# A change to a kernel

A Trainium2 kernel in Tile. Each change is traced through the code before it is run; then its result is given, and at the end why.

## The inputs

From the reference program:

~~~python
D_MODEL = 1024
BATCH = 1
SEQ = 512
DEPTH = 1
CHUNK = 64
Q_BLOCK = 128
HEAD_DIM = 64
N_HEADS_SB = 8
N_HEADS_FOX = 8
D_SB = N_HEADS_SB * HEAD_DIM
D_FOX = N_HEADS_FOX * HEAD_DIM
N_BRANCH = 2
IN_SIZES = (D_SB, D_SB, D_SB, D_SB,
            D_FOX, D_FOX, D_FOX, D_FOX,
            N_HEADS_FOX,
            N_BRANCH * D_MODEL)
D_IN = sum(IN_SIZES)
EPS = 1e-6
NEG_BIG = -1e30
N_MEM = 256
MIX_WIDTH = D_MODEL
DA_WIDTH = MIX_WIDTH // 2
CV_WIDTH = MIX_WIDTH - DA_WIDTH
DA_HEADS = 4
DA_VDIM = DA_WIDTH // DA_HEADS
DA_QKDIM = DA_VDIM // 2
ROT_DIM = DA_QKDIM // 4
ROPE_THETA = 500000.0
CV_KERNEL = 31
X_HEADS = 4
X_HEAD_DIM = D_MODEL // X_HEADS
D_FF = 2816
FFN_KERNEL = 3
Q_COLS = DA_HEADS * 2 * DA_QKDIM
K_COLS = DA_HEADS * 2 * DA_QKDIM
V_COLS = DA_HEADS * DA_VDIM
CV_COLS = 2 * CV_WIDTH
IN_COLS = Q_COLS + K_COLS + V_COLS + CV_COLS
_drawn_inputs = setup_inputs
def setup_inputs(seed=0):
    out = dict(first_inputs(seed))
    for name, value in second_inputs(seed + 1).items():
        if name != "x":
            out[name + "_2"] = value
    return out
def setup_inputs(seed=0):
    import zlib
    import numpy as np
    out = dict(_drawn_inputs(seed))
    spreads = {}
    factors = {'norm_g': 5.564,
     'b_gate': 8.0,
     'norm_mix_g_2': 3.1,
     'lam_q1_2': 8.0,
     'lam_k1_2': 2.839,
     'subln_g_2': 5.929,
     'cv_dw_b_2': 3.525,
     'cv_ln_g_2': 6.006,
     'cv_ln_b_2': 6.723,
     'norm_cross_g_2': 8.0,
     'norm_mem_g_2': 8.0,
     'norm_ffn_g_2': 3.988,
     'norm_final_g_2': 2.855}
    for name, (base, spread) in spreads.items():
        noise = np.random.default_rng([zlib.crc32(name.encode()), seed]).standard_normal(out[name].shape)
        drawn = base * np.exp(spread * noise) if base else spread * noise
        out[name] = __import__('jax').numpy.asarray(drawn.astype(out[name].dtype))
    for name, factor in factors.items():
        out[name] = (out[name] * factor).astype(out[name].dtype)
    return out
~~~

## The kernel

This version passes the check below. Parts that the changes do not touch are left out, as marked.

~~~python
from contextlib import ExitStack
import concourse.bass as bass
import concourse.tile as tile
from concourse import mybir
from concourse._compat import with_exitstack
F32 = mybir.dt.float32
F32R = mybir.dt.float32r
BF16 = mybir.dt.bfloat16
I32 = mybir.dt.int32
AF = mybir.ActivationFunctionType
ALU = mybir.AluOpType
AX = mybir.AxisListType
PSUM = bass.MemoryType.PSUM
DRAM = bass.MemoryType.DRAM
P = 128
T = 512
NT = 4
D = 1024
KD = 8
NM = 256
NF = 22
EPS = 1e-6
NEG = -1e30
LAM_INIT = 0.2
PI = 3.1415925
C2PI = (6.28125, 0.0019350051879882812, 3.019813448190689e-07)
CV_UNITS = (1, 1, 1, 1)
UNITS = {}
N_UNITS = 0
def _add(name, n):
    global N_UNITS
    UNITS[name] = N_UNITS
    N_UNITS += n
for _name, _n in (
    ("shift", 8), ("scale", 8), ("mgate", 8), ("va", 4), ("za", 4), ("zb", 4), ("qa", 4), ("ka", 4),
    ("wf", 1), ("vb", 4), ("qb", 4), ("kb", 4), ("g", 16), ("osb", 4), ("ofox", 4), ("wout", 8),
    ("u2", 8), ("cd", sum(CV_UNITS)), ("v2", 4), ("q2", 4), ("k2", 4), ("mk", 8), ("mv", 8), ("wo2c", 4), ("wo2a", 4), ("cq", 8), ("co", 8),
    ("up", 44), ("down", 24),
):
    _add(_name, _n)
VEC = {}
N_VEC = 0
def _vadd(name, n):
    global N_VEC
    VEC[name] = (N_VEC, n)
    N_VEC += n
# ... lines 47 to 52 left out
    _vadd(_name, _n)
CST = {"ident": (0, 128), "freq": (128, 8), "msb": (136, 128), "mfox": (264, 128), "sel": (392, 1024)}
N_CST = 1416
START_LO = "DDPPPPPPPP"
N_FRONT = 10
AR_BUFS = 8
SQ_AT = (0, 0, 1, 1, 2, 2, 3, 3)
ADA_LOADS = (2, 2, 2, 2, 2, 2)
ADA_AT = (1, 1, 2, 2, 3, 3, 4, 4, 5, 5, 6, 6, 7, 7, 8, 8)
NORM_AT = 4
H_AT = (6, 6, 7, 7, 8, 8, 9, 9)
SPINS = (0, 2, 2, 2, 2, 3, 3, 3, 3, 3)
B1_LO = "DP"
B2_LO = 24 * "P" + 5 * "DP"
SPIN = (6, 8)
DENSE_LO = "DP"
FFN_LO = "DP"
CONV_POOL = (8, 8, 8, 8)
QK_BUFS = 6
N_ZB = 3
TR_TAG = "pv"
HT_TAG = "z"
CP_BUFS = 5
END_POOL = ((), (2, 5))
END_PAIRS = (0, 2, 4, 6)
CQ_PS = "zlzlllll"
BLOCKS = ("q2:0 q2:1 k2:0 k2:1 u2:0 u2:4 v2:0 v2:1 u2:1 u2:5 cd:0 u2:2 u2:6 cd:1 q2:2 q2:3 k2:2 k2:3 cd:2 u2:3 u2:7 "
          "v2:2 v2:3 cd:3 mv:2 mv:3 mv:4 mv:5 mv:6 mv:7 wo2a:0 wo2a:1 wo2a:2 wo2a:3")
AFTER = {4: "q0", 5: "k0", 6: "s0", 7: "t0 q1", 8: "x0 k1", 9: "v0 s1", 10: "n0 t1", 11: "o0 x1", 12: "v1", 13: "n1",
         14: "o1", 18: "q2", 19: "k2", 20: "s2", 21: "t2 q3", 22: "x2 k3", 23: "v2 s3", 24: "n2 t3", 25: "o2 x3",
         26: "v3", 27: "n3", 28: "o3", 29: "l0 l1", 30: "l2", 31: "l3", 32: "l4"}
BACK_AT = 23
FILL_V, FILL_P = 4, 3
@with_exitstack
def block_kernel(ctx, tc, wts, vec, c_row, lam_v, cst, x_t, mem_t, pos, out):
    nc = tc.nc
    pe, act, dve, pool = nc.tensor, nc.scalar, nc.vector, nc.gpsimd
    def f32(ap):
        return ap.bitcast(F32)
    const = ctx.enter_context(tc.tile_pool(name="const", bufs=1))
    wrp = ctx.enter_context(tc.tile_pool(name="wr", bufs=3))
    whp = ctx.enter_context(tc.tile_pool(name="wh", bufs=3))
    wlp = ctx.enter_context(tc.tile_pool(name="wl", bufs=3))
    hp = ctx.enter_context(tc.tile_pool(name="h", bufs=24))
    smp = ctx.enter_context(tc.tile_pool(name="small", bufs=2))
    dramp = ctx.enter_context(tc.tile_pool(name="dram", bufs=1, space=DRAM))
    ps = ctx.enter_context(tc.tile_pool(name="ps", bufs=1, space=PSUM))
    def ps_lin(n=T):
        return ps.tile([P, n], F32, tag="lin", bufs=3, name="lin")
    def ps_z():
        return psz.tile([P, T], F32, tag="z", bufs=3, name="z")
    def ps_pv():
        return psz.tile([P, T], F32, tag="pv", bufs=1, name="pv")
    def ps_sm():
        return ps.tile([P, T], F32, tag="sm", bufs=1, name="sm")
    def htile(dt=F32R):
        return hp.tile([P, T], dt, tag="h", name="h")
    def mm(o, lhsT, rhs, start, stop):
        pe.matmul(o, lhsT=lhsT, rhs=rhs, start=start, stop=stop, skip_group_check=True)
    def load(i, n=D):
        raw = wrp.tile([P, D], F32, tag="wr", name="wr")
        nc.sync.dma_start(out=raw[:, :n], in_=wts[i, :, :n])
        return raw
    lo_on = {"D": dve, "P": pool}
    lo_seq = ["D", 0]
    def lo_engine():
        lo_seq[1] += 1
        return lo_on[lo_seq[0][lo_seq[1] % len(lo_seq[0])]]
    def split(raw, n=D):
        hi = whp.tile([P, D], F32R, tag="wh", name="wh")
        lo = wlp.tile([P, D], F32R, tag="wl", name="wl")
        act.copy(out=hi[:, :n], in_=raw[:, :n])
        lo_engine().tensor_tensor(out=lo[:, :n], in0=raw[:, :n], in1=f32(hi[:, :n]), op=ALU.subtract)
        return hi, lo
    def unit(name, j, n=D):
        return split(load(UNITS[name] + j, n), n)
    def mm3(o, wh, wl, xh, xl, start, stop):
        mm(o, wh, xh, start, False)
        mm(o, wh, xl, False, False)
        mm(o, wl, xh, False, stop)
    def lin_k(o, w, off, xs, start=True, stop=True):
        wh, wl = w
        n = len(xs)
        for j, (xh, xl) in enumerate(xs):
            c = slice(off + j * P, off + (j + 1) * P)
            mm3(o, wh[:, c], wl[:, c], xh, xl, start and j == 0, stop and j == n - 1)
    def chunk(name, c, xs, ps_=None):
        o = (ps_ or ps_lin)()
        lin_k(o, unit(name, c), 0, xs)
        return o
    def tok(name, xs, parts=(0,), ps_=None):
        banks = {p: [o(), o()] for p, o in zip(parts, ps_ or [ps_lin] * len(parts))}
        for kk in range(2):
            for p in parts:
                wh, wl = unit(name, 2 * p + kk)
                tok_unit(banks[p], wh, wl, kk, xs)
        return [banks[p] for p in parts]
# ... lines 150 to 162 left out
    def split_sb(src, hi=None, lo=None):
        hi = htile() if hi is None else hi
        lo = htile() if lo is None else lo
        act.copy(out=hi, in_=src)
        dve.tensor_tensor(out=lo, in0=src, in1=f32(hi), op=ALU.subtract)
        return hi, lo
    def scaled_split(src, g):
        hi, lo = htile(), htile()
        act.activation(out=hi, in_=src, func=AF.Identity, scale=g)
        dve.scalar_tensor_tensor(out=lo, in0=src, scalar=g, in1=f32(hi), op0=ALU.mult, op1=ALU.subtract)
        return hi, lo
    vecs = const.tile([P, N_VEC], F32, name="vecs")
    idf = const.tile([P, P + 8], F32, name="idf")
    start = ExitStack()
    st = start.enter_context(tc.tile_pool(name="start", bufs=1))
    xt0 = st.tile([P, KD, T], F32, name="xt0")
    def V(name, j=0, n=1):
        o = VEC[name][0] + j
        return vecs[:, o:o + n]
    def C(name):
        o, n = CST[name]
        return csts[:, o:o + n]
    ones = const.tile([P, P], F32, name="ones")
    warm = const.tile([P, 1], F32, name="warm")
    ident = idf[:, :P]
    freq = idf[:, P:]
    identb = const.tile([P, P], BF16, name="identb")
    identr = const.tile([P, P], F32R, name="identr")
    msb = const.tile([P, P], BF16, name="msb")
    mfox = const.tile([P, P], BF16, name="mfox")
    def col_sums(accs, ps_=None):
        o = (ps_ or ps_sm)()
        for a, acc in enumerate(accs):
            for i in range(NT):
                pe.matmul(o[:, a * NT + i:a * NT + i + 1], lhsT=acc[:, i * P:(i + 1) * P],
                          rhs=ones[:, 0:1], start=True, stop=True)
        return o[:, :len(accs) * NT]
    def rsq_v(o, v, eng=dve):
        w = o.shape[1]
        t = smp.tile([P, 16], F32, tag="rq", name="rq")[:, :w]
        act.activation(out=t, in_=v, func=AF.Sqrt)
        dve.reciprocal(out=o, in_=t)
        eng.tensor_tensor(out=t, in0=o, in1=o, op=ALU.mult)
        eng.tensor_tensor(out=t, in0=t, in1=v, op=ALU.mult)
        eng.tensor_scalar(out=t, in0=t, scalar1=-0.5, scalar2=1.5, op0=ALU.mult, op1=ALU.add)
        eng.tensor_tensor(out=o, in0=o, in1=t, op=ALU.mult)
    def rsq_bits(o, v, bank):
        w = o.shape[1]
        y = bank[:, 32:32 + w]
        t, g = (smp.tile([P, 16], F32, tag="rq" + n, name="rq")[:, :w] for n in "tg")
        dve.tensor_scalar(out=y.bitcast(I32), in0=v.bitcast(I32), scalar1=1, scalar2=None,
                          op0=ALU.arith_shift_right)
        dve.tensor_scalar(out=y.bitcast(I32), in0=y.bitcast(I32), scalar1=-1, scalar2=0x5F3759DF,
                          op0=ALU.mult, op1=ALU.add)
        dve.tensor_scalar(out=g, in0=v, scalar1=-0.5, scalar2=None, op0=ALU.mult)
        for n in range(3):
            dve.tensor_tensor(out=t, in0=y, in1=g, op=ALU.mult)
            dve.tensor_tensor(out=t, in0=t, in1=y, op=ALU.mult)
            dve.scalar_tensor_tensor(out=o if n == 2 else y, in0=t, scalar=1.5, in1=y, op0=ALU.add, op1=ALU.mult)
    def rsq(o, src, n, eng=dve):
        v = smp.tile([P, 16], F32, tag="rv", name="rv")[:, :o.shape[1]]
        dve.tensor_scalar(out=v, in0=src, scalar1=1.0 / n, scalar2=EPS, op0=ALU.mult, op1=ALU.add)
        rsq_v(o, v, eng)
    def bcast_split(col, nt=NT, eng=dve):
        ch = smp.tile([P, NT], F32R, tag="bch", name="bch")
        cl = smp.tile([P, NT], F32R, tag="bcl", name="bcl")
        act.copy(out=ch[:, :nt], in_=col)
        eng.tensor_tensor(out=cl[:, :nt], in0=col, in1=f32(ch[:, :nt]), op=ALU.subtract)
        return ch, cl
    def bcast_mm(col, b, nt=NT, eng=dve):
        ch, cl = col if isinstance(col, tuple) else bcast_split(col, nt, eng)
        for i in range(nt):
            o = b[:, i * P:(i + 1) * P]
            mm(o, ch[:, i:i + 1].to_broadcast([P, P]), identr, i == 0, False)
            mm(o, cl[:, i:i + 1].to_broadcast([P, P]), identr, False, i == nt - 1)
    def bcast(col, o, nt=NT, eng=dve, ps_=None):
        b = (ps_ or ps_sm)()
        bcast_mm(col, b, nt, eng)
        act.copy(out=o, in_=b[:, :nt * P])
    def add_squares(acc, src, first, scale=1.0):
        if first:
            act.activation(out=acc, in_=src, func=AF.Square, scale=scale)
        else:
            q = smp.tile([P, T], F32, tag="sq", name="sq")
            act.activation(out=q, in_=src, func=AF.Square, scale=scale)
            pool.tensor_tensor(out=acc, in0=acc, in1=q, op=ALU.add)
    kv_d = dramp.tile([4, P, D], F32, name="kv_d")
    ms_d = dramp.tile([8, P, T], F32, name="ms_d")
    ma_d = dramp.tile([KD, P, T], F32, name="ma_d")
    mrc = const.tile([P, 2], F32, name="mrc")
    mrb = const.tile([P, NM], F32, name="mrb")
    shift = const.tile([P, KD], F32, name="shift")
    gain = const.tile([P, KD], F32, name="gain")
    mgate = const.tile([P, KD], F32, name="mgate")
    stp = start.enter_context(tc.tile_pool(name="stp", bufs=1, space=PSUM))
    cb = stp.tile([P, D], F32, name="cb")
    xrb = stp.tile([P, T], F32, name="xrb")
    idle = stp.tile([P, T], F32, tag="idle", bufs=1, name="idle")
    zeros = st.tile([P, T], BF16, name="zeros")
    spun = [idle]
    def spin(n):
        for _ in range(n):
            pe.matmul(spun[0], lhsT=zeros[:, :P], rhs=zeros, start=True, stop=True, skip_group_check=True)
    crow = st.tile([1, D], F32, name="crow")
    ms, mt, raws = [], [], []
    def memory(j):
        raw = st.tile([P, D], F32, tag="mr", bufs=2, name="mr")
        nc.sync.dma_start(out=raw.rearrange("p (k m) -> p k m", k=4),
                          in_=mem_t.rearrange("(k p) m -> p k m", p=P)[:, 4 * j:4 * j + 4])
        raws.append(raw)
        for a in range(2):
            hi, lo = htile(), htile()
            src = raw[:, a * T:(a + 1) * T]
            for e in range(2):
# ... lines 277 to 282 left out
                ms.append((hi[:, m], lo[:, m]))
            mt.extend((hi, lo))
    def memory_squares():
        for raw in raws:
            act.activation(out=raw, in_=raw, func=AF.Square)
        s = raws[0]
        dve.tensor_tensor(out=s, in0=s, in1=raws[1], op=ALU.add)
        dve.tensor_tensor(out=s[:, :T], in0=s[:, :T], in1=s[:, T:], op=ALU.add)
        dve.tensor_tensor(out=mrb, in0=s[:, :NM], in1=s[:, NM:T], op=ALU.add)
    raw_of, split_of = {}, {}
    def mem_load(n):
        if n < N_FRONT:
            raw_of[n] = load(UNITS["mk"] + n)
    def mem_split(n):
        if n < N_FRONT:
            lo_seq[:] = START_LO[n], -1
            split_of[n] = split(raw_of.pop(n))
            mem_load(n + 3)
# ... lines 301 to 317 left out
        def out_():
            if kk:
                act.copy(out=q, in_=o)
                for i in range(2):
                    nc.gpsimd.dma_start(out=kv_d[2 + i, :, h * 256:(h + 1) * 256], in_=q[:, i * 256:(i + 1) * 256])
        return out_
    def mem_unit(n):
        q = st.tile([P, T], F32, tag="kvo", bufs=3, name="kvo") if n < 8 or n % 2 else None
        w = split_of.pop(n)
        if n >= 8:
            return memory_values(n - 8, w, ms, q)
        o = ps_lin()[:, :NM]
        lin_k(o, w, 0, ms)
        return lambda: (act.copy(out=q[:, :NM], in_=o),
                        nc.gpsimd.dma_start(out=kv_d[n // 4, :, (n % 4) * NM:(n % 4 + 1) * NM], in_=q[:, :NM]))
    mod = st.tile([P, 2 * KD], F32, name="mod")
    xacc = st.tile([P, T], F32, name="xacc")
    gain0 = st.tile([P, KD], F32, name="gain0")
    xrc = st.tile([P, NT], F32, name="xrc")
    ada_raw = []
    def ada_load():
        i = len(ada_raw)
        r = st.tile([P, D], F32, tag="ar", bufs=AR_BUFS, name="ar")
        nc.sync.dma_start(out=r, in_=wts[UNITS[("shift", "scale")[i % 2]] + i // 2])
        ada_raw.append(r)
    def ada(i):
        r, j, m = ada_raw[i], i // 2, mod[:, i:i + 1]
        dve.scalar_tensor_tensor(out=r, in0=r, scalar=1.0, in1=cb, op0=ALU.mult, op1=ALU.mult, accum_out=m)
        if i % 2 == 0:
            act.activation(out=shift[:, j:j + 1], in_=m, func=AF.Identity, bias=V("b_shift", j))
        else:
            act.activation(out=gain[:, j:j + 1], in_=m, func=AF.Identity, scale=V("norm_g", j),
                           bias=gain0[:, j:j + 1])
    def load_x(k):
        nc.sync.dma_start(out=xt0[:, k:k + 2], in_=x_t[k * P:(k + 2) * P].rearrange("(k p) t -> p k t", p=P))
    def squares_x(i):
        if i == 0:
            act.activation(out=xacc, in_=xt0[:, 0], func=AF.Square)
            return
        q = st.tile([P, T], F32, tag="xq", bufs=3, name="xq")
        act.activation(out=q, in_=xt0[:, i], func=AF.Square)
        dve.tensor_tensor(out=xacc, in0=xacc, in1=q, op=ALU.add)
    def token_h(j):
        sh = shift[:, j:j + 1]
        y = stp.tile([P, T], F32, tag="idle", bufs=1, name="y")
        dve.scalar_tensor_tensor(out=y, in0=xt0[:, j], scalar=gain[:, j:j + 1], in1=xrb, op0=ALU.mult, op1=ALU.mult)
        hi, lo = htile(), htile()
        act.activation(out=hi, in_=y, func=AF.Identity, bias=sh)
        hs.append((hi, lo))
        return lambda: dve.scalar_tensor_tensor(out=lo, in0=y, scalar=sh, in1=f32(hi), op0=ALU.add, op1=ALU.subtract)
    hs = []
    E_ = mybir.EngineType
    with tc.manual_schedule(engines={E_.PE, E_.Activation, E_.DVE, E_.Pool, E_.SP}):
        nc.sync.dma_start(out=vecs, in_=vec)
        nc.sync.dma_start(out=idf, in_=cst[:, :P + 8])
        nc.sync.dma_start(out=crow, in_=c_row)
        dve.memset(ones, 1.0)
        dve.memset(zeros, 0.0)
# ... lines 376 to 390 left out
        for _ in range(4):
            ada_load()
        mem_split(0)
        mem_split(1)
        spun[0] = ps_sm()
        rest = []
        for n in range(N_FRONT):
            if n < len(ADA_LOADS):
                for _ in range(ADA_LOADS[n]):
                    ada_load()
            mem_split(n + 2)
            for k in range(KD):
                if SQ_AT[k] == n:
                    squares_x(k)
            out_ = mem_unit(n)
            spin(SPINS[n])
            if n == NORM_AT:
                for i in range(NT):
# ... lines 409 to 423 left out
                    rest.append(token_h(j))
        rest.pop()()
        memory_squares()
    for i, t in enumerate(mt):
        nc.sync.dma_start(out=ms_d[i], in_=f32(t))
    csts = st.tile([P, D], F32, tag="ar", bufs=AR_BUFS, name="csts")
    nc.sync.dma_start(out=csts[:, :CST["sel"][0]], in_=cst[:, :CST["sel"][0]])
    dve.tensor_copy(out=identb, in_=ident)
    dve.tensor_copy(out=msb, in_=C("msb"))
    dve.tensor_copy(out=mfox, in_=C("mfox"))
    start.close()
    psz = ctx.enter_context(tc.tile_pool(name="psz", bufs=1, space=PSUM))
    ROWS = (((0, 0),), ((1, 0), (3, 384)), ((2, 0),))
    BW = (512, 512, 256)
    COLS = (((3, 0),), ((2, 0), (0, 384)), ((1, 0),))
    E, O = slice(0, 64), slice(64, 128)
    class Lows:
        def __init__(self, ap, n=2):
            self.t, self.n = [], 0
            for j in range(n):
                le, lo = (ap.tile([P, T], F32R, name=f"kl{j}{x}") for x in "eo")
                pool.memset(f32(le[O]), 0.0)
                pool.memset(f32(lo[E]), 0.0)
                self.t.append((le, lo))
        def next(self):
            self.n += 1
            return self.t[self.n % len(self.t)]
    def qk_tiles(ap, lows, n=8):
        return [ap.tile([P, T], F32R, tag="qk", bufs=n, name="qk") for _ in range(4)] + [lows.next()]
    def q_stack(o, scale, qe, qo):
        act.activation(out=qe[E], in_=o[E], func=AF.Copy, scale=scale)
        act.activation(out=qo[O], in_=o[O], func=AF.Copy, scale=scale)
        dve.scalar_tensor_tensor(out=qe[O], in0=o[E], scalar=scale, in1=f32(qe[E]), op0=ALU.mult, op1=ALU.subtract)
        dve.scalar_tensor_tensor(out=qo[E], in0=o[O], scalar=scale, in1=f32(qo[O]), op0=ALU.mult, op1=ALU.subtract)
    def k_stack(o, ke, ko, kl):
        act.copy(out=ke[E], in_=o[E])
        act.copy(out=ko[O], in_=o[O])
        nc.sync.dma_start(out=f32(ke[O]), in_=f32(ke[E]))
        nc.sync.dma_start(out=f32(ko[E]), in_=f32(ko[O]))
        dve.tensor_tensor(out=kl[0][E], in0=o[E], in1=f32(ke[E]), op=ALU.subtract)
        dve.tensor_tensor(out=kl[1][O], in0=o[O], in1=f32(ko[O]), op=ALU.subtract)
    def row_scores(zz, i, odd, qkt, mask, first, extra=None):
        qe, qo, ke, ko, kl = qkt
        q, k = (qo, ko) if odd else (qe, ke)
        t = slice(i * P, (i + 1) * P)
        mm(zz, q[:, t], k[:, i * P:], first, False)
        mm(zz, q[:, t], kl[odd][:, i * P:], False, False)
        if extra is not None:
            sel, f = extra
            mm(zz, sel, f[:, i * P:], False, False)
        mm(zz[:, :P], identb, mask, False, True)
    def transposed(pt, ap, ps_=ps_z, order=(0, 1, 2)):
        out_ = {}
        where = {i: (b, o) for b, parts in enumerate(ROWS) for i, o in parts}
        for b in order:
            parts = COLS[b]
# ... lines 480 to 485 left out
            hi = ap.tile([P, BW[b]], F32R, tag=f"th{b}", bufs=1, name="th")
            lo = ap.tile([P, BW[b]], F32R, tag=f"tl{b}", bufs=1, name="tl")
# ... lines 488 to 492 left out
    def p_tiles(ap):
        return [ap.tile([P, BW[b]], F32, tag=f"p{b}", bufs=2, name="p") for b in range(3)]
    b1 = ExitStack()
    b1p = b1.enter_context(tc.tile_pool(name="b1", bufs=1))
    gp = b1.enter_context(tc.tile_pool(name="gp", bufs=1))
    selr = gp.tile([P, 8, P], F32R, name="selr")
    sels = wrp.tile([P, D], F32, tag="wr", name="wr")
    nc.sync.dma_start(out=sels, in_=cst[:, CST["sel"][0]:])
    pool.tensor_scalar(out=selr.rearrange("p a b -> p (a b)"), in0=sels, scalar1=1.0, scalar2=None, op0=ALU.mult)
    at_st = ExitStack()
    ap = at_st.enter_context(tc.tile_pool(name="att", bufs=1))
    lows = Lows(ap)
    mixed = [ps_lin, ps_z]
    def ps_mixed():
        return mixed.pop()()
    def values(name, first=False):
        v = ap.tile([P, NT, 4, 4, 64], F32R, tag="v", name="v")
        if first:
            banks = tok(name, hs, (0, 1), (ps_z, ps_mixed))
        else:
            banks = tok(name, hs, (0,)) + tok(name, hs, (1,))
        for half in range(2):
            for tp, o in enumerate(banks[half]):
                for a in range(2):
                    i = 2 * tp + a
# ... lines 518 to 522 left out
    def silu(name, c):
        o = chunk(name, c, hs)
        t = ap.tile([P, T], F32, tag="zs", bufs=4, name="zs")
        act.activation(out=t, in_=o, func=AF.Sigmoid)
        dve.tensor_tensor(out=t, in0=o, in1=t, op=ALU.mult)
        return t
    def qk(qn, kn, c):
        qe, qo, ke, ko, kl = qkt = qk_tiles(ap, lows)
        q_stack(chunk(qn, c, hs), 0.125, qe, qo)
        k_stack(chunk(kn, c, hs), ke, ko, kl)
        return qkt
    def head_out(v, p, odd, tt, zs):
        pv = ps_pv()
        for c in (3, 2, 1, 0):
            w = (c + 1) * P
            vs = v[:, c, p, 2 * odd:2 * odd + 2].rearrange("p a d -> p (a d)")
            mm(pv[:, :w], vs, tt[c][0], c == 3, False)
            mm(pv[:, :w], vs, tt[c][1], False, c == 0)
        r, x = (O, E) if odd else (E, O)
        y = ap.tile([P, T], F32, tag="y", bufs=2, name="y")
        act.copy(out=y[r], in_=pv[x])
        dve.tensor_tensor(out=y[r], in0=pv[r], in1=y[r], op=ALU.add)
        pool.tensor_tensor(out=zs[r], in0=zs[r], in1=y[r], op=ALU.mult)
    def stick_head(qkt, v, p, odd, zs):
        pt = p_tiles(ap)
        for b, parts in enumerate(ROWS):
# ... lines 549 to 552 left out
            om = ap.tile([P, T], F32, tag="om", bufs=2, name="om")
            act.activation(out=om[:, :w], in_=z[:, :w], func=AF.Sigmoid, scale=-1.0)
            act.activation(out=pt[b], in_=z[:, :w], func=AF.Sigmoid)
            for i, o in parts:
                e = o + T - i * P - 1
                dve.tensor_tensor_scan(out=om[:, o:e], data0=om[:, o:e], data1=om[:, o:e], initial=1.0,
                                       op0=ALU.mult, op1=ALU.bypass)
                (dve if b == 0 else pool).tensor_tensor(out=pt[b][:, o + 1:e + 1], in0=pt[b][:, o + 1:e + 1],
                                                        in1=om[:, o:e], op=ALU.mult)
        head_out(v, p, odd, transposed(pt, ap), zs)
    ya = []
    nxt = qk("qa", "ka", 0)
    for p in range(4):
# ... lines 566 to 573 left out
        if p < 3:
            nxt = qk("qa", "ka", p + 1)
    o = ps_sm()
    for i in range(2):
        mm(o[:, i:i + 1], mrb[:, i * P:(i + 1) * P], ones[:, 0:1], True, True)
    rsq(mrc, o[:, :2], D)
    bcast(mrc, mrb, 2)
    lamt = smp.tile([P, T], F32, tag="sq", name="lamt")
    nc.sync.dma_start(out=lamt[:, :256], in_=lam_v)
    lv = lamt[:, :256].rearrange("p (a b d) -> p a b d", a=2, b=2)
    lw = lamt[:, 256:384].rearrange("p (a d) -> p a d", a=2)
    dve.tensor_tensor(out=lw, in0=lv[:, :, 0], in1=lv[:, :, 1], op=ALU.mult)
    lams = smp.tile([P, 2], F32, tag="nm2", bufs=4, name="lams")
    dve.tensor_reduce(out=lams, in_=lw, axis=AX.X, op=ALU.add)
    act.activation(out=lams, in_=lams, func=AF.Exp)
    nlam = const.tile([P, 1], F32, name="nlam")
    dve.tensor_tensor(out=nlam, in0=lams[:, 1:2], in1=lams[:, 0:1], op=ALU.subtract)
    dve.tensor_scalar(out=nlam, in0=nlam, scalar1=-LAM_INIT, scalar2=None, op0=ALU.add)
    posi = smp.tile([P, NT], I32, tag="posi", bufs=1, name="posi")
    nc.sync.dma_start(out=posi, in_=pos)
    posf = smp.tile([P, NT], F32, tag="posf", bufs=1, name="posf")
    dve.tensor_copy(out=posf, in_=posi)
    ang = smp.tile([P, NT, 8], F32, tag="ang", bufs=1, name="ang")
    rk = smp.tile([P, NT, 8], F32, tag="rk", bufs=1, name="rk")
    rkh = smp.tile([P, NT, 8], F32, tag="rkh", bufs=1, name="rkh")
    cosb = const.tile([P, NT, 8], F32, name="cosb")
    sinb = const.tile([P, NT, 8], F32, name="sinb")
    for i in range(NT):
        dve.tensor_scalar(out=ang[:, i], in0=freq, scalar1=posf[:, i:i + 1], scalar2=None, op0=ALU.mult)
    MAGIC = 12582912.0
    def ts(o, i, a, op):
        dve.tensor_scalar(out=o, in0=i, scalar1=a, scalar2=None, op0=op)
# ... lines 606 to 622 left out
    ft = gp.tile([P, T], F32, tag="f", bufs=3, name="ft")
    fm = gp.tile([P, T], F32, tag="f", bufs=3, name="fm")
    nF = gp.tile([P, T], F32R, name="nF")
# ... lines 626 to 633 left out
    fh = gp.tile([P, T], F32R, tag="f", bufs=3, name="fh")
# ... lines 635 to 638 left out
    def gate_chunk(c):
        o = chunk("g", c, hs)
        t = gp.tile([P, T], F32, tag="gt", bufs=8, name="gt")
        act.activation(out=t, in_=o, func=AF.Sigmoid, bias=V("b_gate", c))
        return t
    g0 = []
    def gate_ada(q):
        acc = gp.tile([P, 256], F32, tag="acc", bufs=2, name="acc")
        for kk in range(2):
            r = load(UNITS["mgate"] + 2 * q + kk)
            for j in range(4):
                k = 4 * kk + j
                w = r[:, j * 256:(j + 1) * 256]
                if k == 0:
                    dve.tensor_scalar(out=acc, in0=w, scalar1=V("c", k), scalar2=None, op0=ALU.mult)
                else:
                    dve.scalar_tensor_tensor(out=acc, in0=w, scalar=V("c", k), in1=acc, op0=ALU.mult, op1=ALU.add)
        o = ps_sm()
        for a in range(2):
            mm(o[:, a:a + 1], acc[:, a * P:(a + 1) * P], ones[:, 0:1], True, True)
        dve.tensor_tensor(out=mgate[:, 2 * q:2 * q + 2], in0=o[:, :2], in1=V("b_mgate", 2 * q, 2), op=ALU.add)
    def first_branch(j):
        w = unit("osb", j)
        for b in range(2):
            o = ps_lin()
            lin_k(o, w, b * 512, ya)
            c = 2 * j + b
            dve.tensor_tensor(out=g0[c], in0=o, in1=g0[c], op=ALU.mult)
            nc.sync.dma_start(out=ma_d[c], in_=g0[c])
    def fox_head(qkt, v, p, odd, zs):
        pt = p_tiles(ap)
        for b, parts in enumerate(ROWS):
# ... lines 671 to 674 left out
            for i, o in parts:
                zz = z[:, o:o + T - i * P]
                pp = pt[b][:, o:o + T - i * P]
                nm = smp.tile([P, 1], F32, tag="nm", bufs=4, name="nm")
                dve.reduce_max(out=nm, in_=zz, axis=AX.X, negate=True)
                sm = smp.tile([P, 1], F32, tag="smc", bufs=4, name="smc")
# ... lines 681 to 703 left out
    xr_st = ctx.enter_context(tc.tile_pool(name="xres", bufs=1, side="right"))
    xr = xr_st.tile([P, KD, T], F32, name="xr")
    for k in range(0, KD, 4):
        nc.sync.dma_start(out=xr[:, k:k + 4], in_=x_t[k * P:(k + 4) * P].rearrange("(k p) t -> p k t", p=P))
    lo_seq[:] = DENSE_LO, -1
    merged = []
    for j in range(4):
        w = unit("ofox", j)
        for b in range(2):
# ... lines 713 to 715 left out
            ma = gp.tile([P, T], F32, tag="f", bufs=3, name="ma")
            nc.sync.dma_start(out=ma, in_=ma_d[c])
            dve.tensor_tensor(out=g1[c], in0=o, in1=g1[c], op=ALU.mult)
            dve.tensor_tensor(out=g1[c], in0=g1[c], in1=ma, op=ALU.add)
            merged.append(split_sb(g1[c]))
    gfm = const.tile([P, KD], F32, name="gfm")
    dve.tensor_tensor(out=gfm, in0=V("final_g", 0, KD), in1=V("g_mix", 0, KD), op=ALU.mult)
    nacc = xr_st.tile([P, 2, T], F32, name="nacc")
# ... lines 724 to 732 left out
    r1c = const.tile([P, NT], F32, name="r1c")
    r12c = const.tile([P, NT], F32, name="r12c")
    rb = xr_st.tile([P, 2, T], F32, name="rb")
    cs = col_sums([nacc[:, 0], nacc[:, 1]])
    t4 = const.tile([P, NT], F32, name="t4")
    t5 = const.tile([P, NT], F32, name="t5")
# ... lines 739 to 743 left out
    rsq_v(r1c, t4)
    r1b = ps_pv()
    bcast_mm(r1c, r1b)
    b2 = ExitStack()
    b2p = b2.enter_context(tc.tile_pool(name="b2", bufs=1))
    PADW = T + 30
# ... lines 750 to 752 left out
    sg8 = b2p.tile([P, 1], F32, name="sg8")
    dve.tensor_scalar(out=sg8, in0=V("subln"), scalar1=1.0 - LAM_INIT, scalar2=None, op0=ALU.mult)
    v2h = b2p.tile([P, NT, T], F32R, name="v2h")
    v2l = b2p.tile([P, NT, T], F32R, name="v2l")
# ... lines 757 to 760 left out
    fill_v, fill_p = [], []
    def fill(n, q=fill_v):
        for _ in range(min(n, len(q))):
            q.pop(0)()
# ... lines 765 to 767 left out
    def names():
        for b in BLOCKS.split():
            n, j = b.split(":")
            yield n, int(j)
    blocks = list(names())
    raw_of, split_of, banks = {}, {}, {}
    def block_load(i):
        if i < len(blocks):
            raw_of[i] = load(UNITS[blocks[i][0]] + blocks[i][1])
    def block_split(i):
        if i < len(blocks):
            lo_seq[:] = B2_LO[i], -1
            split_of[i] = split(raw_of.pop(i))
            block_load(i + 3)
    ms2 = []
    def memory_back():
        for i in range(4):
            hi, lo = htile(), htile()
            nc.sync.dma_start(out=f32(hi), in_=ms_d[2 * i])
            nc.sync.dma_start(out=f32(lo), in_=ms_d[2 * i + 1])
            ms2.extend((hi[:, e * NM:(e + 1) * NM], lo[:, e * NM:(e + 1) * NM]) for e in range(2))
    def projected(name, half, kk, w):
# ... lines 790 to 794 left out
        for tp, o in enumerate(banks.pop(name)):
            if name == "v2":
                for a in range(2):
                    i = 2 * tp + a
# ... lines 799 to 811 left out
            ta, tb = (smp.tile([P, 2, 4, 8], F32, tag="ro" + x, bufs=1, name="ro") for x in "ab")
            t1, t2 = og[:, :, :, 0:8], og[:, :, :, 8:16]
            dve.tensor_tensor(out=ta, in0=t2, in1=sb_, op=ALU.mult)
            dve.tensor_tensor(out=tb, in0=t1, in1=sb_, op=ALU.mult)
            dve.tensor_tensor(out=t1, in0=t1, in1=cb, op=ALU.mult)
            dve.tensor_tensor(out=t2, in0=t2, in1=cb, op=ALU.mult)
            dve.tensor_tensor(out=g[:, :, :, 0:8], in0=t1, in1=ta, op=ALU.subtract)
            dve.tensor_tensor(out=g[:, :, :, 8:16], in0=t2, in1=tb, op=ALU.add)
            rows_of.setdefault((name, half), []).append(qs)
    rows_of, later = {}, []
    def glu(j, w):
# ... lines 823 to 825 left out
        if j < 4:
            cp = cps[c] = b2p.tile([P, PADW], F32, tag="cp", bufs=CP_BUFS, name="cp")
# ... lines 828 to 831 left out
        sg = b2p.tile([P, T], F32, tag="cpr", bufs=2, name="sg")
        dve.tensor_tensor(out=sg, in0=o, in1=rb[:, 0], op=ALU.mult)
        def gate():
            act.activation(out=sg, in_=sg, func=AF.Sigmoid)
            pool.tensor_tensor(out=cp[:, :T], in0=cp[:, :T], in1=sg, op=ALU.mult)
        def parts():
            xs = tuple(b2p.tile([P, PADW], F32R, tag=t, bufs=2, name=t) for t in ("cph", "cpl"))
            gates[c] = split_sb(cp, *xs)
        later.extend((gate, parts))
    conv_units = [(c, g) for c in range(4) for g in range(CV_UNITS[c])]
    sums = {}
    def conv(n, w):
        c, g = conv_units[n]
        cp = cps[c]
        xh, xl = gates[c]
        def tap(j):
            return cp[:, 30 - j:30 - j + T], V("cv_w", c * 31 + j)
        if g == 0:
            fill(99)
            sums[c] = ps_sm()
        cz = sums[c]
        lin_k(cz, w, 0, [(xh[:, 30 - j:30 - j + T], xl[:, 30 - j:30 - j + T]) for j in range(8 * g, 8 * g + 8)],
              start=g == 0, stop=g == CV_UNITS[c] - 1)
# ... lines 855 to 857 left out
        def pool_tap(j):
            x_, w_ = tap(j)
            if j == 31 - npool:
                act.activation(out=cb_, in_=x_, func=AF.Identity, scale=w_, bias=V("cv_b", c))
            else:
                pr = b2p.tile([P, T], F32, tag="cpr", bufs=2, name="cpr")
                act.activation(out=pr, in_=x_, func=AF.Copy, scale=w_)
                pool.tensor_tensor(out=cb_, in0=cb_, in1=pr, op=ALU.add)
            left[c] -= 1
        def vector_tap(j):
            x_, w_ = tap(j)
            dve.scalar_tensor_tensor(out=cz, in0=x_, scalar=w_, in1=cz, op0=ALU.mult, op1=ALU.add)
        def last():
            while left[c]:
                fill(1, fill_p)
            ca = b2p.tile([P, PADW], F32, tag="cp", bufs=CP_BUFS, name="ca")[:, :T]
            dve.tensor_tensor(out=ca, in0=cz, in1=cb_, op=ALU.add)
            cacc.append(ca)
            if c:
                dve.tensor_tensor(out=csum, in0=cacc[0] if c == 1 else csum, in1=ca, op=ALU.add)
        npool = left[c] = CONV_POOL[c]
        fill_p.extend(lambda j=j: pool_tap(j) for j in range(31 - npool, 31))
        fill_v.extend(lambda j=j: vector_tap(j) for j in range(8 * CV_UNITS[c], 31 - npool))
        fill_v.append(last)
    def norm_mean():
        o = lns["mean"] = ps_z()
        pe.matmul(o, lhsT=ones, rhs=csum, start=True, stop=True)
    def norm_squares():
        for c in range(4):
            dve.scalar_tensor_tensor(out=cacc[c], in0=lns["mean"], scalar=-1.0 / T, in1=cacc[c],
                                     op0=ALU.mult, op1=ALU.add)
            q = b2p.tile([P, T], F32, tag="p0", bufs=4, name="q")
            act.activation(out=q, in_=cacc[c], func=AF.Square)
            if c:
                dve.tensor_tensor(out=csum, in0=q0 if c == 1 else csum, in1=q, op=ALU.add)
            q0 = q
    def norm_var():
        lvar = lns["var"] = ps_z()
        for i in range(NT):
            pe.matmul(lvar[:, i:i + 1], lhsT=csum[:, i * P:(i + 1) * P], rhs=ones[:, 0:1], start=True, stop=True)
        muc = b2p.tile([P, NT], F32, name="muc")
        v = lvar[:, 16:16 + NT]
        dve.tensor_scalar(out=v, in0=lvar[:, :NT], scalar1=1.0 / T, scalar2=EPS, op0=ALU.mult, op1=ALU.add)
        rsq_bits(muc, v, lvar)
        lns["r"] = bcast_split(muc)
    def norm_bcast():
        lns["b"] = ps_z()
        bcast_mm(lns["r"], lns["b"])
    def norm_out():
        for c in range(4):
            dve.tensor_tensor(out=cacc[c], in0=cacc[c], in1=lns["b"], op=ALU.mult)
            act.activation(out=cacc[c], in_=cacc[c], func=AF.Silu, scale=V("ln_g", c), bias=V("ln_b", c))
            y2c.append(split_sb(cacc[c]))
    heads = [{} for _ in range(4)]
    def head_t(h, name):
        z = (ps_pv if h % 2 else ps_z)()
        qs, a = rows_of[name, h // 2], h % 2
        for i in range(NT):
            pe.transpose(z[:, i * P:(i + 1) * P], qs[i // 2][:, i % 2, a * P:(a + 1) * P], ident)
        return z
    def step_q(h):
        d = heads[h]
        d["q"] = [b2p.tile([P, T], F32R, tag="qk", bufs=QK_BUFS, name="qk") for _ in range(2)]
        q_stack(head_t(h, "q2"), 0.125, *d["q"])
    def step_k(h):
        d = heads[h]
        d["k"] = [b2p.tile([P, T], F32R, tag="qk", bufs=QK_BUFS, name="qk") for _ in range(2)] + [lows2.next()]
        k_stack(head_t(h, "k2"), *d["k"])
        d["pt"], d["pq"] = ([b2p.tile([P, BW[b]], F32, tag=f"p{b}", bufs=4, name="p") for b in range(3)]
                            for _ in range(2))
        d["s0"] = smp.tile([P, NT], F32, tag="s0", name="s0")
    def rows(h, bs):
# ... lines 930 to 932 left out
        for b in bs:
            if BW[b] <= 256:
                z = ps_z()
                zz[b] = z[:, :256], z[:, 256:]
            else:
                zz[b] = ps_z(), ps_z()
            for m in (1, 0):
# ... lines 940 to 942 left out
        tiles = sorted((i, b, o) for b in bs for i, o in ROWS[b])
        for i, b, o in tiles:
            n = slice(o, o + T - i * P)
            nm = smp.tile([P, 2], F32, tag="nm2", bufs=4, name="nm2")
            s_ = small[i] = smp.tile([P, 1], F32, tag="smc", bufs=4, name="smc")
            for m in (1, 0):
                dve.reduce_max(out=nm[:, m:m + 1], in_=zz[b][m][:, n], axis=AX.X, negate=True)
                if m:
                    act.activation(out=pq[b][:, n], in_=zz[b][1][:, n], func=AF.Exp, bias=nm[:, 1:2], accum_out=s_)
                else:
                    act.activation(out=zz[b][0][:, n], in_=zz[b][0][:, n], func=AF.Exp, bias=nm[:, 0:1],
                                   accum_out=s0[:, i:i + 1])
        fill(2 if len(bs) == 1 else 1)
        for i, b, o in tiles:
            n, s_ = slice(o, o + T - i * P), small[i]
# ... lines 958 to 961 left out
    def step_x(h):
        heads[h]["tt"] = transposed(heads[h]["pt"], b2p, order=(2, 1, 0))
    def step_v(h):
        d = heads[h]
        tt, pv = d["tt"], ps_pv()
        for c in (3, 2, 1, 0):
            hc = slice(h * P, (h + 1) * P)
            mm3(pv[:, :(c + 1) * P], v2h[:, c, hc], v2l[:, c, hc], tt[c][0], tt[c][1], c == 3, c == 0)
        d["ah"] = b2p.tile([P, T], F32, tag="at", bufs=1, name="ah")
        d["aq"] = smp.tile([P, T], F32, tag="sq", name="aq")
        act.activation(out=d["aq"], in_=pv, func=AF.Square)
        act.copy(out=d["ah"], in_=pv)
        act.activation(out=d["s0"], in_=d["s0"], func=AF.Square, scale=EPS ** 0.5)
    def step_n(h):
        d = heads[h]
        o = ps_lin()
        cs = col_sums([d["aq"]], lambda: o)
        v = o[:, 16:16 + NT]
        dve.scalar_tensor_tensor(out=v, in0=cs, scalar=1.0 / P, in1=d["s0"], op0=ALU.mult, op1=ALU.add)
        rsq_bits(d["s0"], v, o)
        d["s0"] = bcast_split(d["s0"])
    def step_o(h):
        d = heads[h]
        b = ps_lin()
        bcast_mm(d["s0"], b)
        dve.tensor_tensor(out=b, in0=d["ah"], in1=b, op=ALU.mult)
        y2a.append(scaled_split(b, sg8))
    def out_a(j, w):
        for b in range(2):
            c = 2 * j + b
            o = (ps_lin, ps_z)[b]()
            lin_k(o, w, b * 512, y2a)
            dve.tensor_tensor(out=xr[:, c], in0=o, in1=xr[:, c], op=ALU.add)
# ... lines 995 to 997 left out
    with tc.manual_schedule(engines={E_.PE, E_.Activation, E_.DVE, E_.Pool}):
# ... lines 999 to 1002 left out
        for i, (name, j) in enumerate(blocks):
            if i == BACK_AT:
                memory_back()
            block_split(i + 2)
            w = split_of.pop(i)
            if name == "u2":
                glu(j, w)
            elif name == "cd":
                conv(j, w)
            elif name == "wo2a":
                out_a(j, w)
            elif name == "mv":
                memory_values(j, w, ms2, smp.tile([P, T], F32, tag="sq", name="kvo") if j % 2 else None)()
            else:
                projected(name, j // 2, j % 2, w)
            for st_ in AFTER.get(i, "").split():
                if st_ == "l0":
                    fill(99)
                if st_[0] == "l":
                    norm[int(st_[1])]()
                else:
                    steps[st_[0]](int(st_[1]))
            if later:
                later.pop(0)()
            fill(FILL_V)
            fill(FILL_P, fill_p)
    lo_seq[:] = DENSE_LO, -1
    us = []
# ... lines 1031 to 1044 left out
    b3p = b3.enter_context(tc.tile_pool(name="b3", bufs=1))
    kvs = []
    for i in range(4):
        raw = wrp.tile([P, D], F32, tag="wr", name="wr")
        nc.sync.dma_start(out=raw, in_=kv_d[i])
        hi = b3p.tile([P, D], F32R, name=f"kvh{i}")
        lo = b3p.tile([P, D], F32R, name=f"kvl{i}")
# ... lines 1052 to 1062 left out
    def cross_q(h):
        qh = []
        for a in range(2):
            o = chunk("cq", 2 * h + a, us, CQ_PS[2 * h + a] == "z" and ps_z)
            qf = b3p.tile([P, T], F32, tag="qf", bufs=2, name="qf")
            dve.scalar_tensor_tensor(out=qf, in0=o, scalar=1.0 / 16.0, in1=rb[:, 0], op0=ALU.mult, op1=ALU.mult)
            hi, lo = (b3p.tile([P, T], F32R, tag="cq", bufs=8, name="cq") for _ in range(2))
            qh.append(split_sb(qf, hi=hi, lo=lo))
        return qh
    def cross_head(h, qh):
        pt = b3p.tile([P, NT, NM], F32, tag="pt", bufs=2, name="pt")
        for tp in range(2):
# ... lines 1075 to 1084 left out
            nm = smp.tile([P, 2], F32, tag="nm2", bufs=4, name="nm2")
            z3 = z.rearrange("p (a b) -> p a b", a=2)
            dve.reduce_max(out=nm, in_=z3, axis=AX.X, negate=True)
            sm = smp.tile([P, 2], F32, tag="sm2", bufs=4, name="sm2")
# ... lines 1089 to 1096 left out
        for j in range(2):
# ... lines 1098 to 1100 left out
            hi = b3p.tile([P, T], F32R, tag="pth", bufs=3, name="pth")
            lo = b3p.tile([P, T], F32R, tag="ptl", bufs=3, name="ptl")
# ... lines 1103 to 1127 left out
    b4p = b4.enter_context(tc.tile_pool(name="b4", bufs=1))
    zs = []
    lo_seq[:] = FFN_LO, -1
    def ztile(i):
        if i < 4:
            return htile()
        return b4p.tile([P, T], F32R, tag="zz", bufs=2 * (NF - 4), name="zz")
    def conv3(c):
        o = chunk("up", c, us)
        up = b4p.tile([P, T + 2], F32, tag="up", bufs=2, name="up")
        pool.memset(up[:, T:], 0.0)
        dve.tensor_tensor(out=up[:, :T], in0=o, in1=rb[:, 0], op=ALU.mult)
        r = b4p.tile([P, T], F32, tag="cv", bufs=3, name="cv")
        act.activation(out=r, in_=up[:, 2:], func=AF.Copy, scale=V("ffn_w", c * 3))
        for j in (1, 2):
            dve.scalar_tensor_tensor(out=r, in0=up[:, 2 - j:2 - j + T], scalar=V("ffn_w", c * 3 + j), in1=r,
                                     op0=ALU.mult, op1=ALU.add)
        return r
# ... lines 1146 to 1164 left out
    H = T // 2
    ks = [(last[k // 8], k % 8, zs[k]) for k in range(NF)]
    halves = (slice(0, H), slice(H, T))
    def end_products(o, half, lo, hi):
        for k in range(lo, hi):
            (wh, wl), j, (xh, xl) = ks[k]
            c, t = slice(j * P, (j + 1) * P), halves[half]
            mm3(o, wh[:, c], wl[:, c], xh[:, t], xl[:, t], k == 0, k == NF - 1)
    def end_squares(o, half):
        xc = xr[:, KD - 1, halves[half]]
        dve.tensor_tensor(out=xc, in0=o, in1=xc, op=ALU.add)
        q = smp.tile([P, T], F32, tag="sq", name="sq")[:, :H]
        act.activation(out=q, in_=xc, func=AF.Square)
        return q
    def end_sums(cs, src, first):
        for i in range(2):
            mm(cs[:, i:i + 1], src[:, i * P:(i + 1) * P], ones[:, 0:1], first and i == 0, not first)
    def end_norm(cs, half):
        rc = r1c[:, 2 * half:2 * half + 2]
        rsq(rc, cs[:, :2], D)
        return bcast_split(rc, 2)
# ... lines 1186 to 1202 left out
        o0, o1, c0, c1 = ps_lin(), ps_lin(), ps_sm(), ps_z()
        o0, o1 = o0[:, :H], o1[:, :H]
# ... lines 1205 to 1225 left out
    def cols(w):
        k, n = w.shape
        return w.reshape(k // P, P, n // P, P).transpose(2, 1, 0, 3).reshape(n // P, P, k)
    def halves(w):
        n = w.shape[1]
        return w.reshape(2, 4, P, n // 256, 256).transpose(3, 0, 2, 1, 4).reshape(n // 128, P, D)
# ... lines 1232 to 1249 left out
    cd = np.zeros((sum(CV_UNITS), P, 8, P), np.float32)
# ... lines 1251 to 1270 left out
    def put(name, v):
        o, n = VEC[name]
        vec[:, o:o + n] = v.reshape(n, P).T
# ... lines 1274 to 1311 left out
def _build(arrays):
    import concourse.bacc as _bacc
    nc = _bacc.Bacc("TRN2", target_bir_lowering=False, num_devices=1)
    ins, args = {}, []
    for name, a in arrays.items():
        ins[f"in_{name}"] = a
        args.append(nc.dram_tensor(f"in_{name}", a.shape, mybir.dt.from_np(a.dtype), kind="ExternalInput").ap())
    args.append(nc.dram_tensor("out_0", (D, T), F32, kind="ExternalOutput").ap())
    with tile.TileContext(nc, schedule_with_timeline_sim=True) as tc:
        block_kernel(tc, *args)
    return nc, ins
def kernel(**inputs):
    import numpy as np
    from concourse.bass_utils import run_bass_kernel_spmd as _run
    nc, ins = _build(_layout({k: np.asarray(v) for k, v in inputs.items()}))
    r = _run(nc, [ins], core_ids=[0])
    return np.ascontiguousarray(r.results[0]["out_0"].T[::-1])[None]
~~~

## The check

Each version is built for the chip and then run in the instruction-level simulator with its race detector on. The run must end, and the outputs must be finite and agree with the reference within bounds. A version can fail by a data race, a semaphore race, a deadlock, NaN or inf, wrong values, a read of memory that it has not written, or a refusal by the build. The simulator fills memory that was never written with NaN and refuses most reads of bytes that still belong to an earlier tile. Tile gives a tile its slot at its first write; tiles of one tag take their slots in the order in which the code first writes them, while other ready work may be reordered; a deadlock over slots is found when the kernel is built. The race detector takes semaphore waits and drains, with what follows from them, as order. Queue order serves between TensorE's matmuls and transposes, except in the row-tile case below; on another engine it does not order a compute instruction's write after an earlier compute instruction's read, whatever the distance. It also counts as data races, when nothing orders them, two engines on one PSUM bank and 32-partition quadrant, reads included; two matmuls from different row tiles of one tiling mode into one bank and quadrant; and two Pool instructions in which different Q7 cores both read or both write the same 16 partitions, the cores being counted from each operand's start partition. A wait on an engine's compute instruction covers its earlier compute instructions. Most reads of SBUF or PSUM bytes last written under another tensor's name are refused, padding included.

## Change 1, to the kernel above

~~~diff
--- before.py
+++ after.py
@@ -53,7 +53,7 @@
     _vadd(_name, _n)
 CST = {"ident": (0, 128), "freq": (128, 8), "msb": (136, 128), "mfox": (264, 128), "sel": (392, 1024)}
 N_CST = 1416
-START_LO = "DDPPPPPPPP"
+START_LO = "DDDPPPPPPP"
 N_FRONT = 10
 AR_BUFS = 8
 SQ_AT = (0, 0, 1, 1, 2, 2, 3, 3)
@@ -63,7 +63,7 @@
 H_AT = (6, 6, 7, 7, 8, 8, 9, 9)
 SPINS = (0, 2, 2, 2, 2, 3, 3, 3, 3, 3)
 B1_LO = "DP"
-B2_LO = 24 * "P" + 5 * "DP"
+B2_LO = 23 * "P" + "DPPDPDPDPDP"
 SPIN = (6, 8)
 DENSE_LO = "DP"
 FFN_LO = "DP"
@@ -76,12 +76,12 @@
 END_POOL = ((), (2, 5))
 END_PAIRS = (0, 2, 4, 6)
 CQ_PS = "zlzlllll"
-BLOCKS = ("q2:0 q2:1 k2:0 k2:1 u2:0 u2:4 v2:0 v2:1 u2:1 u2:5 cd:0 u2:2 u2:6 cd:1 q2:2 q2:3 k2:2 k2:3 cd:2 u2:3 u2:7 "
-          "v2:2 v2:3 cd:3 mv:2 mv:3 mv:4 mv:5 mv:6 mv:7 wo2a:0 wo2a:1 wo2a:2 wo2a:3")
+BLOCKS = ("q2:0 q2:1 k2:0 k2:1 u2:0 u2:4 v2:0 v2:1 u2:1 u2:5 cd:0 q2:2 q2:3 k2:2 k2:3 cd:1 u2:2 u2:6 v2:2 u2:3 u2:7 "
+          "v2:3 cd:2 mv:2 mv:3 cd:3 mv:4 mv:5 wo2a:0 wo2a:1 mv:6 mv:7 wo2a:2 wo2a:3")
 AFTER = {4: "q0", 5: "k0", 6: "s0", 7: "t0 q1", 8: "x0 k1", 9: "v0 s1", 10: "n0 t1", 11: "o0 x1", 12: "v1", 13: "n1",
-         14: "o1", 18: "q2", 19: "k2", 20: "s2", 21: "t2 q3", 22: "x2 k3", 23: "v2 s3", 24: "n2 t3", 25: "o2 x3",
-         26: "v3", 27: "n3", 28: "o3", 29: "l0 l1", 30: "l2", 31: "l3", 32: "l4"}
-BACK_AT = 23
+         14: "o1", 15: "q2", 16: "k2", 17: "s2", 18: "t2 q3", 19: "x2 k3", 20: "s3", 21: "t3", 22: "v2 x3", 23: "n2", 24: "o2 v3", 25: "n3", 26: "o3",
+         30: "l0 l1", 31: "l2", 32: "l3 l4"}
+BACK_AT = 22
 FILL_V, FILL_P = 4, 3
 @with_exitstack
 def block_kernel(ctx, tc, wts, vec, c_row, lam_v, cst, x_t, mem_t, pos, out):
@@ -398,10 +398,10 @@
             if n < len(ADA_LOADS):
                 for _ in range(ADA_LOADS[n]):
                     ada_load()
-            mem_split(n + 2)
             for k in range(KD):
                 if SQ_AT[k] == n:
                     squares_x(k)
+            mem_split(n + 2)
             out_ = mem_unit(n)
             spin(SPINS[n])
             if n == NORM_AT:
@@ -424,8 +424,8 @@
                     rest.append(token_h(j))
         rest.pop()()
         memory_squares()
-    for i, t in enumerate(mt):
-        nc.sync.dma_start(out=ms_d[i], in_=f32(t))
+        for i, t in enumerate(mt):
+            nc.sync.dma_start(out=ms_d[i], in_=f32(t))
     csts = st.tile([P, D], F32, tag="ar", bufs=AR_BUFS, name="csts")
     nc.sync.dma_start(out=csts[:, :CST["sel"][0]], in_=cst[:, :CST["sel"][0]])
     dve.tensor_copy(out=identb, in_=ident)
@@ -578,7 +578,7 @@
         mm(o[:, i:i + 1], mrb[:, i * P:(i + 1) * P], ones[:, 0:1], True, True)
     rsq(mrc, o[:, :2], D)
     bcast(mrc, mrb, 2)
-    lamt = smp.tile([P, T], F32, tag="sq", name="lamt")
+    lamt = gp.tile([P, T], F32, tag="f", bufs=3, name="lamt")
     nc.sync.dma_start(out=lamt[:, :256], in_=lam_v)
     lv = lamt[:, :256].rearrange("p (a b d) -> p a b d", a=2, b=2)
     lw = lamt[:, 256:384].rearrange("p (a d) -> p a d", a=2)
@@ -589,7 +589,7 @@
     nlam = const.tile([P, 1], F32, name="nlam")
     dve.tensor_tensor(out=nlam, in0=lams[:, 1:2], in1=lams[:, 0:1], op=ALU.subtract)
     dve.tensor_scalar(out=nlam, in0=nlam, scalar1=-LAM_INIT, scalar2=None, op0=ALU.add)
-    posi = smp.tile([P, NT], I32, tag="posi", bufs=1, name="posi")
+    posi = gp.tile([P, NT], I32, name="posi")
     nc.sync.dma_start(out=posi, in_=pos)
     posf = smp.tile([P, NT], F32, tag="posf", bufs=1, name="posf")
     dve.tensor_copy(out=posf, in_=posi)
@@ -847,8 +847,9 @@
         def tap(j):
             return cp[:, 30 - j:30 - j + T], V("cv_w", c * 31 + j)
         if g == 0:
-            fill(99)
-            sums[c] = ps_sm()
+            if c < 3:
+                fill(99)
+            sums[c] = (ps_pv if c == 3 else ps_sm)()
         cz = sums[c]
         lin_k(cz, w, 0, [(xh[:, 30 - j:30 - j + T], xl[:, 30 - j:30 - j + T]) for j in range(8 * g, 8 * g + 8)],
               start=g == 0, stop=g == CV_UNITS[c] - 1)
~~~

### Trace

1. Hunks in order.
- `START_LO`: the lo subtraction of front unit 2 moves from Pool to DVE (tag `wl`).
- `B2_LO`: new engine string for the block splits.
- `BLOCKS`, `AFTER`, `BACK_AT`: new order of units and head steps; touches `lin`, `z`, `pv`, `sm`, and `cp`, `cph`/`cpl`, `cpr`, `qk`, `p*`, `th*`/`tl*`, `at`, `sq`, `s0`, `h`.
- Front loop: `mem_split(n + 2)` goes after `squares_x`.
- The `ms_d` stores enter the manual schedule.
- `lamt` moves to `gp` tag `f`; `posi` moves to `gp`.
- `conv`: c = 3 skips `fill(99)` and takes bank `pv`.

2. Lengths. `BLOCKS` is now: 0-3 q2:0 q2:1 k2:0 k2:1; 4 u2:0; 5 u2:4; 6, 7 v2:0 v2:1; 8 u2:1; 9 u2:5; 10 cd:0; 11-14 q2:2 q2:3 k2:2 k2:3; 15 cd:1; 16 u2:2; 17 u2:6; 18 v2:2; 19 u2:3; 20 u2:7; 21 v2:3; 22 cd:2; 23, 24 mv:2 mv:3; 25 cd:3; 26, 27 mv:4 mv:5; 28, 29 wo2a:0 wo2a:1; 30, 31 mv:6 mv:7; 32, 33 wo2a:2 wo2a:3. That is 34, and `B2_LO` is 23 + 11 = 34. No index overruns, and no unit is lost or doubled. `START_LO` keeps ten letters.

3. Front loop. Does `mem_split` after `squares_x` make a cycle? At n = 0 ACT now issues squares 0 and 1, then the copy of split 2. The squares need only x loads, which must already precede them in the program (the lines are left out). The SP order of `ada_load` and `mem_load` is unchanged, because `squares_x` issues no DMA. DVE issues the `xacc` add, then unit 2's lo; both wait only on earlier ACT work. `wh`/`wl` have three slots for units n, n+1, n+2. This closes.

4. `ms_d` stores. They come last on SP inside the region and read `mt` tiles already written in `memory`. The readback in `memory_back` is far later through the same DRAM tile, so its dependency is tracked. Nothing inside the region waits on them.

5. `lamt` and `posi`. `lamt` is the first `f` tile; the DMA writes columns 0:256 and `lw` writes 256:384 before the reduce reads them. Its last read is that reduce, which depends on no later `f` tile, so `fh` or another third follower can get the slot. `posi` has one writer (the DMA) and one printed reader (`posf`). Growth in `gp` is one small tile, balanced by the one leaving `smp`. This closes.

6. Data readiness of heads. q2 step at 15 needs q2:3 (12); k2 at 16 needs k2:3 (14); v2 at 22 needs v2:3 (21). Sequence for head 2: s 17, t 18, x 19, v 22, n 23, o 24. Head 3: q 18, k 19, s 20, t 21, x 22, v 24, n 25, o 26. `y2a` is appended in order 0, 1, 2, 3, complete at 26, before wo2a:0 at 28.

7. Single-slot tags of the heads. `th*`/`tl*` have one buffer: x2 fills them at 19 and x3 would overwrite them at 22. The string is `"v2 x3"`, so PE reads head 2 first. `at` has one: `ah` of head 2 is written at 22 and read at o2, and `"o2 v3"` puts that read first. `s0` has two: heads 2 and 3 live together, heads 0 and 1 finished by 13. `p*` have four, two per head: heads 2 and 3 fit. `qk` has six; q3 comes after t2 as before. `bch`/`bcl` hold one pair between n and o.

8. Convolution inputs. `later` pops one item per block. u2:4 at 5 gives gate 5, parts 6; u2:5 gives 9, 10; u2:6 gives 17, 18; u2:7 gives 20, 21. The readers are cd:0 at 10, cd:1 at 15, cd:2 at 22, cd:3 at 25, all later. `cph` has two: parts 2 at 18 replaces parts 0, read at 10; parts 3 at 21 replaces parts 1, read at 15.

9. Fill queues. Each conv queues taps 8..22, 15 items, plus `last`, 16 in all; 8 pool taps. cd:1 at 15: four there, four at 16, a few in s2, four at 17, the rest at 18; its pool taps end at 17 (3 + 3 + 2). Could `sg` (tag `cpr`, two slots) block pool taps? In 17 `sg` is live only until the gate popped in the same block, and `last` is not reached in s2, so no pool tap falls between.
cd:2 at 22: 12 left, then 8 at 23, 4 at 24. Pool taps end at 24. At 25 conv 3 appends 16 behind the 4; `fill(FILL_V)` then runs exactly those 4, including conv 2's `last`, before `fill(FILL_P, fill_p)` starts conv 3's pool taps. So even a one-slot `cb_` (its line is left out) is read before conv 3 overwrites it. Conv 3 finishes at 29; `l0` at 30 starts with `fill(99)` anyway.

10. Bank `pv` for c = 3. It has one slot. The prior user is v3 at 24, read by ACT's Square and copy in the same step; the matmul at 25 waits for them. No later printed step asks for `pv` while conv 3 holds it to 29: n3 and o3 use `lin`, out_a `lin` and `z`, norm `z`. Without it conv 3 would need `sm` while conv 2's taps still held it; the new bank removes that cycle.

11. `lin` with three slots. v2:2 at 18 to v2:3 at 21 now spans u2:3 and u2:7. If both projection banks and glu use `lin` (lines left out), two are held and one serves u2:3 then u2:7, each read by DVE or ACT soon after. The steps between use `z` and `pv`. At 11 o0 and at 13 n1 take the third slot beside a held pair. `memory_values` ran before `psz` existed, so it cannot use `z`; it holds one bank over a pair, beside n2 at 23 or o3 at 26. Fits, provided a freed slot can be taken out of rotation; Tile allocates from a pool of free slots.

12. `cp`, five slots. First writes: cp0, cp1, ca0 (about 13), cp2 (16), ca1 (18), cp3 (19), ca2 (25), ca3 (29). cp3 takes cp0's slot, ca2 takes cp1's, ca3 takes cp2's; all taps of each precede its `last`. Live at most five. A strict rotation would land ca3 on live ca0, but allocation is from free slots, so this closes.

13. `h`, 24 slots. At 22, before `block_split`, `memory_back` asks for 8 with y2a of two heads (4) and `us` (16). The last reader of `us`, v2:3, is at 21, so slots free without anything later. Then ms2 8 + y2a 8 + y2c 8 = 24 at 32. `sq`: aq of head 2 is read at 23, before mv:3's buffer and v3's aq at 24. Norm: l1 at 30, l2 at 31, l3 and l4 at 32, in order; `cacc` is complete.

14. Nothing fails on the printed lines. The riskiest access is conv 3's accumulation in the single `pv` bank, closed by v3 being the last `step_v` at 24 and its ACT reads; second is the held `lin` pair. The forecast is a pass, with residual doubt about slot deadlock in unseen lines.

Verdict before the run: it passes the check (chance of passing: 79 in 100).

### Result

The version passed the check. It also gave the right result on a Trainium2 chip.

## Why change 1 passed

A near version deadlocked:

~~~text
DeadlockException: Deadlock detected!
Tile wr_6816 (needed by I-6817, InstDMACopy from kernel.py::114) is waiting for a slot of tag 'wr' (without tag= or offset=, a tile's tag is its name) of pool 'wr' (bufs=3); all of that tag's slots are held by wr_6515, wr_6645, wr_6730.
Tile ah_6794 (needed by I-6797, InstTensorCopy from kernel.py::974) is waiting for a slot of tag 'at' of pool 'b2' (bufs=1); all of that tag's slots are held by ah_6685.
Tile pv_6900 (needed by I-6901, InstMatmult from kernel.py::111) is waiting for a slot of tag 'pv' (without tag= or offset=, a tile's tag is its name) of pool 'psz' (bufs=1); all of that tag's slots are held by pv_6781.
[cut]
~~~

From that version to this one:

~~~diff
--- before.py
+++ after.py
@@ -80,6 +80,6 @@
           "v2:3 cd:2 mv:2 mv:3 cd:3 mv:4 mv:5 wo2a:0 wo2a:1 mv:6 mv:7 wo2a:2 wo2a:3")
 AFTER = {4: "q0", 5: "k0", 6: "s0", 7: "t0 q1", 8: "x0 k1", 9: "v0 s1", 10: "n0 t1", 11: "o0 x1", 12: "v1", 13: "n1",
-         14: "o1", 15: "q2", 16: "k2", 17: "s2", 18: "t2 q3", 19: "x2 k3", 20: "s3", 21: "t3", 22: "v2 x3", 23: "n2 v3",
-         24: "o2 n3", 25: "o3", 30: "l0 l1", 31: "l2", 32: "l3 l4"}
+         14: "o1", 15: "q2", 16: "k2", 17: "s2", 18: "t2 q3", 19: "x2 k3", 20: "s3", 21: "t3", 22: "v2 x3", 23: "n2", 24: "o2 v3", 25: "n3", 26: "o3",
+         30: "l0 l1", 31: "l2", 32: "l3 l4"}
 BACK_AT = 22
 FILL_V, FILL_P = 4, 3
~~~

The place that the near version breaks is tag `at` (`bufs=1`). `step_v` writes `ah` with `act.copy(out=d["ah"], in_=pv)`. Only `step_o` reads it, in `dve.tensor_tensor(out=b, in0=d["ah"], ...)`. The string `24: "o2 v3"` puts head 2's read before head 3's write.

The near version has `23: "n2 v3"` and `24: "o2 n3"`, so head 3's copy precedes head 2's read. The message agrees: `ah_6794`, needed by the InstTensorCopy I-6797, waits for `ah_6685`.

The cycle is likely this. ACT, in program order under `manual_schedule`, stops at that copy. At block 24, `block_split(26)` queues its hi copy behind it. `B2_LO[26]` is `D`, so DVE's lo subtraction waits for that hi, and `o2`'s read of the old `ah` stands behind it on DVE.

The other lines of the message fit as consequences. `pv_6781`, likely head 3's product, is not released because its copy is stuck, so `pv_6900`, likely conv 3's bank, waits. The `wr` slots are probably held by raws whose splits cannot proceed.

The deciding rule comes from the code and the message: where queues keep program order, the last read of a one-slot tile must not wait for work queued behind the next tile's first write, and issuing that read before the write rules this out as long as neither the read nor what it depends on waits for a slot that later work frees.

The trace in hindsight. The forecast was right. Step 7 decided it: it names `at` as a one-slot tag and `"o2 v3"` as the line that puts the read first. Step 14 ranks the `pv` bank as riskiest; in the near version that wait likely only followed from the stuck `ah` copy. Steps 9, 11 and 13 rest partly on left-out lines (`cb_`, the banks of `projected`, `glu` and `memory_values`, the steps table), and steps 11 and 12 on free-slot allocation. The pass settles that no slot cycle remains in this version, including the `lin` and `cp` doubts, and the chip run gave the right result.

To carry over. When head steps are reordered under a manual schedule, check for each one-slot tag that the previous tile's last read is issued before the next tile's first write, and follow what queues behind that write on its engine.
